# A change to a kernel

A Trainium2 kernel in raw Bass. Each change is traced through the code before it is run; then its result is given, and at the end why.

## The inputs

From the reference program:

~~~python
D_MODEL = 1024
BATCH = 1
SEQ = 256
DEPTH = 2
DEC_BATCH = 8
DEC_SEQ = 1
PAST_LEN = 2048
PAGE_SIZE = 128
D_MIX = D_MODEL
D_CONV = D_MIX // 2
D_LRU = D_MIX - D_CONV
N_LRU_HEADS = 8
LRU_HEAD_DIM = D_LRU // N_LRU_HEADS
SHORT_CONV_W = 3
LRU_CONV_W = 4
LRU_C = 8.0
D_IN = 3 * D_CONV + 2 * D_LRU
N_MEM = 256
N_MEM_HEADS = 4
MEM_HEAD_DIM = D_MODEL // N_MEM_HEADS
D_FF = 2816
N_EXPERTS = 8
TOP_K = 2
D_FF_EXPERT = 1408
N_DENSE = (DEPTH + 1) // 2
N_MOE = DEPTH // 2
EPS = 1e-6
kernel_name = 'hybrid_shortconv_rglru_xattn_moe_step'
~~~

The reference program's inputs, by name, type and shape:

~~~text
x_prompt: float32 [1, 256, 1024]
x_sample: float32 [8, 1, 1024]
state_shortconv: float32 [2, 8, 2, 512]
state_lru_conv: float32 [2, 8, 3, 512]
state_lru_h: float32 [2, 8, 512]
cache_mem_k: float32 [2, 8, 256, 4, 256]
cache_mem_v: float32 [2, 8, 256, 4, 256]
mem_prompt: float32 [1, 256, 1024]
norm_mix: float32 [2, 1024]
w_in: float32 [2, 1024, 2560]
w_short_conv: float32 [2, 3, 512]
w_lru_conv: float32 [2, 4, 512]
b_lru_conv: float32 [2, 512]
w_lru_a: float32 [2, 8, 64, 64]
b_lru_a: float32 [2, 512]
w_lru_x: float32 [2, 8, 64, 64]
b_lru_x: float32 [2, 512]
lru_lambda: float32 [2, 512]
norm_conv_out: float32 [2, 512]
norm_lru_out: float32 [2, 512]
w_mix_out: float32 [2, 1024, 1024]
norm_xattn: float32 [2, 1024]
norm_mem: float32 [2, 1024]
w_q: float32 [2, 1024, 1024]
w_k: float32 [2, 1024, 1024]
w_v: float32 [2, 1024, 1024]
w_o: float32 [2, 1024, 1024]
norm_ffn: float32 [2, 1024]
w_ff_gate: float32 [1, 1024, 2816]
w_ff_up: float32 [1, 1024, 2816]
w_ff_down: float32 [1, 2816, 1024]
w_router: float32 [1, 1024, 8]
w_moe_gate: float32 [1, 8, 1024, 1408]
w_moe_up: float32 [1, 8, 1024, 1408]
w_moe_down: float32 [1, 8, 1408, 1024]
norm_final: float32 [1024]
~~~

## The kernel

This version passes the check below. Parts that the changes do not touch are left out, as marked.

~~~python
import concourse.bass as bass
from concourse import mybir
from contextlib import ExitStack
import numpy as np
D = 1024
KT = D // 128
SEQ, DEC = 256, 8
T = SEQ + DEC
DEPTH = 2
G = 4
NZ = 20
MEM = 256
# ... lines 13 to 15 left out
E, FE = 8, 1408
FET = FE // 128
# ... lines 18 to 36 left out
CAPS = (96, 64)
SLOT0 = (0, CAPS[0])
SLOTS = sum(CAPS)
GRP = CAPS[0] // 32
HALF = 2
UPW, DNQ = FE // 4, D // 4
# ... lines 43 to 48 left out
def moe_rows(u):
    kind, _, j = moe_phase(u)
    return (3 * j, min(3, FET - 3 * j)) if kind == "down" else (2 * j, 2)
# ... lines 52 to 71 left out
def build(nc, x_in, mem_in, pk_in, dense_in, gu_in, down_in, moe_in, lru_in, router_in, cache_in,
# ... lines 73 to 77 left out
    with ctx:
# ... lines 79 to 110 left out
        def at(name, offset, shape, dt=f32):
            size = int(np.prod(shape[1:])) * (2 if dt == bf16 else 4)
            assert offset + size <= AREA * 4, name
            return nc.alloc_sbuf_tensor_at(name, shape, dt, offset=base + offset)
# ... lines 115 to 122 left out
        kts = [at(f"kt{i}", o, [128, KT, MEM]) for i, o in enumerate((24576, 16384))]
        vt = at("vt", 32768, [128, MT, D])
        z = at("z", 40960, [128, NZ, T])
        sq = at("sq", 40960, [128, KT, T])
        xc, rg, ig, av = (at(nm, 62080 + 4224 * i, [128, G, T]) for i, nm in enumerate(("xc", "rg", "ig", "av")))
        th = at("th", 40960, [128, G, T])
        hs = at("hs", 45184, [128, G, T])
        hf = at("hf", 71040, [128, KT, T])
        qt = at("qt", 40960, [128, KT, T])
        sq_d = at("sq_d", 71040, [128, KT, T])
        xq = at("xq", 61696, [128, 2, KT, T], f32r)
        qm = at("qm", 49408, [128, KT, DEC, 32])
        pr = [at(f"pr{i}", 57600 + 2048 * i, [128, 2, MEM]) for i in range(2)]
        ptr = [at(f"ptr{i}", 61696 + 2048 * i, [128, MT, SEQ]) for i in range(2)]
        ptm = at("ptm", 65792, [128, MT, HEADS, DEC, 32])
        ps_s = at("ps_s", 73984, [128, MEM])
        o_s = at("o_s", 75008, [128, D])
        h_hi = at("h_hi", 24576, [128, FFT, T], f32r)
        h_lo = at("h_lo", 47808, [128, FFT, T], f32r)
        sg = [at(f"sg{i}", 71040 + 1056 * i, [128, T]) for i in range(2)]
        hff = [at(f"hff{i}", 73152 + 1056 * i, [128, T]) for i in range(2)]
        dsc = at("dsc", 80512, [128, T])
        xb = at("xb", 49408, [128, 2, KT, T], f32r)
        xb_hi, xb_lo = xb[:, 0], xb[:, 1]
        xs = at("xs", 66304, [128, KT, 2 * DEC], f32r)
        ht = at("ht", 0, [128, 2, 2, D], f32r)
        hts = at("hts", 16384, [128, D], f32r)
# ... lines 150 to 161 stand in the diff
        rw = at("rw", 25600, [128, KT, E])
        iot_i = at("iot_i", 34080, [128, 128], i32)
        wsum = at("wsum", 34592, [128, E])
        top = at("top", 34688, [128, 3, 8])
        topi = at("topi", 34784, [128, 3, 8], u32)
        topf = at("topf", 34880, [128, 3, 8])
        m1 = at("m1", 80576, [128, 3, E])
        m2 = at("m2", 80672, [128, 3, E])
        msk = at("msk", 35168, [128, 3, E], bf16)
        gt = at("gt", 80768, [128, 3, 4])
        tri = at("tri", 35296, [128, 128], bf16)
        one_b = at("one_b", 35552, [128, 128], bf16)
        cnt = at("cnt", 80832, [128, 8])
        valid = at("valid", 35840, [128, 3, E])
        one_8 = at("one_8", 35936, [128, 128], bf16)
        tri_8 = at("tri_8", 36192, [128, 128], bf16)
        rtk = at("rtk", 80864, [128, 3])
        rsk = at("rsk", 80896, [128, 3])
        slot_vs = at("slot_v", 80928, [128, 2, 2, 2])
        strip_vs = at("strip_v", 80960, [128, 2, GRP, 2])
        iot = at("iot", 79488, [128, 128])
        moved = at("moved", 76032, [128, E, E])
        moves = at("moves", 76288, [128, 3, E, E])
        load = at("load", 77056, [128, E])
        loads = at("loads", 77088, [128, E])
        place_u = at("place_u", 77120, [128, E], u32)
# ... lines 188 to 194 left out
        ps = ctx.enter_context(nc.psum_tensor("ps", [128, 8, 512], f32))
# ... lines 196 to 232 left out
        oh_ready, ga_mm, ga_cp, oht_mm, oht_cp, small_mm, small_cp = (sem(n) for n in (
# ... lines 234 to 266 left out
        def gather_bank(g):
            return (2, 5, 6, 7)[g]
# ... lines 269 to 279 left out
        def over_pair(row):
            w = row.shape[-1]
            return row[:].unsqueeze(1).to_broadcast([128, 2, w])
# ... lines 283 to 393 left out
        def _(pool):
# ... lines 395 to 421 left out
            for l in range(DEPTH):
# ... lines 423 to 427 left out
                for m in range(2):
                    for half in range(2):
                        q = slice(64 * half, 64 * half + 64)
# ... lines 431 to 450 left out
                if l == DEPTH - 1:
# ... lines 452 to 459 left out
                    pool.memset(hts[:].bitcast(f32), 0.0).then_inc(consts, 1)
                    pool.memset(sel[:].bitcast(f32), 0.0).then_inc(consts, 1)
# ... lines 462 to 472 left out
                if l:
                    for j in range(4):
# ... lines 475 to 481 left out
                        elif j == 1:
# ... lines 483 to 487 left out
        def _(act):
# ... lines 489 to 495 left out
            def hi_of(off, k, s):
                c, w = halves(k)[s]
                m = 2 * k + s
                act.activation(whi[m % 4][:, 0:w], raw[:, k % RAWS, c:c + w], ACT.Copy).then_inc(hi_done, 1)
# ... lines 500 to 514 left out
            def norm_hi(name, src, dst, ks=range(0, KT, 2)):
                for k in ks:
                    act.wait_ge(n_h, nh_of(name, k + 2))
                    act.activation(dst[:, k:k + 2], src(k), ACT.Copy).then_inc(n_hi, 1)
            def stage_hi(name, dst, k):
                act.activation(dst[:, k], x[:, k], ACT.Copy, scale=stage_gain(name, k)).then_inc(x_h, 1)
            def mem_hi(l, ks):
                for k in ks:
                    c = PK["g_mem"] + k
                    act.activation(m_hi[:, k], memn[:, k], ACT.Copy, scale=pk[:, l, c:c + 1]).then_inc(m_h, 1)
# ... lines 525 to 529 left out
            def attn_hi(l, h):
                act.wait_ge(ov_mm, HEADS * l + h + 1)
                act.activation(a_hi[:, HT * h:HT * h + 2, 0:SEQ], ps[:, 2 + h % 2, :].rearrange(
                    "p (a t) -> p a t", a=2), ACT.Copy).then_inc(at_hi, 1)
# ... lines 534 to 536 left out
            act.activation(whi[0][:, 0:DW // 2], raw[:, 0, 0:DW // 2], ACT.Copy).then_inc(hi_done, 1)
# ... lines 538 to 554 left out
            for l in range(DEPTH):
# ... lines 556 to 568 left out
                def mem_col():
                    act.wait_ge(rc_mm, 1)
                    act.activation(rcol[:], ps[:, 6, 0:4], ACT.Copy).then_inc(rc_cp, 1)
# ... lines 572 to 594 left out
                def short_conv_base():
                    act.wait_ge(cx_done, l + 1)
                    for t in range(G):
                        act.activation(z[:, ZX + t], z[:, ZC + t], ACT.Copy,
# ... lines 599 to 617 left out
                def valued(j, body=None):
                    def run():
# ... lines 620 to 623 left out
                        for t in range(MT):
                            ins = act.activation(vt[:, t, j * 256:j * 256 + 256], ps[:, 2 * (k % 2) + t, 0:256],
                                                 ACT.Copy, scale=rcol[:, 2 * t:2 * t + 1])
# ... lines 627 to 682 left out
                for g in range(2):
                    act.activation(a_hi[:, :, SEQ + 4 * g:SEQ + 4 * g + 4], sample_out(g), ACT.Copy).then_inc(at_hi, 1)
# ... lines 685 to 697 left out
                def token_major(j):
                    c = slice(256 * j, 256 * j + 256)
                    b = (4, 5, 6) if j < 3 else (7, 1, 0)
                    for t in range(2):
                        act.wait_ge(tk_mm, 3 * j + t + 1)
                        act.activation(ht[:, t, :, c], ps[:, b[t], :].rearrange("p (h c) -> p h c", h=2),
                                       ACT.Copy).then_inc(tk_cp, 1)
                    act.wait_ge(tk_mm, 3 * j + 3)
                    act.activation(hts[0:2 * DEC, c], ps[0:2 * DEC, b[2], 0:256], ACT.Copy).then_inc(tk_cp, 1)
# ... lines 707 to 751 left out
            def gathered(n, groups, w):
                for g in groups:
                    act.wait_ge(ga_mm, n * 4 + (g + 1))
                    act.activation(xg[:, 2 * g:2 * g + 2, 0:w], ps[:, gather_bank(g), 0:2 * SLOTS].rearrange(
                        "p (a c) -> p a c", a=2)[:, :, 0:w], ACT.Copy).then_inc(ga_cp, 1)
            act.wait_ge(g_in, 1)
            act.activation(gt[:, :, 1], gt[:, :, 0], ACT.Exp).then_inc(g_exp, 1)
            gathered(0, (0, 1), CAPS[0])
# ... lines 760 to 762 left out
            with act.Fori(0, rounds) as r:
                for p in range(4):
# ... lines 765 to 776 left out
                    def hidden_out(e):
                        for t0, t1, b in ((0, 5, 6), (10, 11, 5)):
                            act.wait_ge(hx_mm, it * 6 + (3 * e + (1 if t0 == 0 else 3)))
                            act.activation(hx[e][:, t0:t1], ps[:, b, 0:(t1 - t0) * CAPS[0]].rearrange(
                                "p (a c) -> p a c", c=CAPS[0])[:, :, 0:CAPS[e]], ACT.Copy).then_inc(hx_cp, 1)
                    def y_hi():
                        act.wait_ge(moe_used, it * PAIR_CHUNKS + 20)
                        b = y_banks(0)[0]
                        act.activation(a_hi[0:CAPS[0], 0:3, 0:DNQ],
                                       ps[0:CAPS[0], b:b + 2, :].rearrange("p b (q c) -> p (b q) c", c=DNQ)[:, 0:3],
                                       ACT.Copy, scale=slot_vs[0:CAPS[0], p % 2, 0, 0:1]).then_inc(y_h, 1)
                    def y_hi_moved():
                        act.wait_ge(y_t, it + 1)
                        act.activation(a_hi[0:CAPS[0], 3, 0:DNQ], yt[0:CAPS[0]], ACT.Copy).then_inc(y_h, 1)
                    def y_hi_halves():
                        act.wait_ge(moe_used, it * PAIR_CHUNKS + 24)
                        b = y_banks(1)[0]
                        for h in range(HALF):
                            q = slice(64 * h, 64 * h + 64)
                            act.activation(a_hi[q, 4 + 2 * h:6 + 2 * h, 0:DNQ],
                                           ps[q, b, :].rearrange("p (q c) -> p q c", c=DNQ), ACT.Copy,
                                           scale=slot_vs[q, p % 2, 1, 0:1]).then_inc(y_h, 1)
                    if p == 0:
                        gathered(it, (2, 3), SLOTS)
                    gate(0)
                    if p == 0:
                        act.wait_ge(small_mm, r + 1)
                        act.activation(xg[:, 0:4, SLOT0[1]:SLOTS], ps[:, 7, 0:4 * CAPS[1]].rearrange("p (k c) -> p k c", k=4),
                                       ACT.Copy).then_inc(small_cp, 1)
                    hidden_out(0)
                    gate(1)
# ... lines 808 to 816 stand in the diff
            for j in range(2):
                act.wait_ge(scat_add, rounds * 32 + (2 * j + 2))
                square(sq_f[:, 2 * j:2 * j + 2], x[:, 2 * j:2 * j + 2])
            for k in range(4, KT):
                act.wait_ge(scat_add, rounds * 32 + (k + 1))
                square(sq_f[:, k], x[:, k])
            act.wait_ge(n_ss, order["fin"] + 1)
            act.activation(rt[:, 0:QT], ps[:, 0, 0:QT], ACT.Sqrt, bias=epsb[:, 0:1], scale=1.0 / D).then_inc(n_rt, 1)
            for k in range(4, KT):
                c = PK["g_fin"] + k
                act.activation(hf[:, k], x[:, k], ACT.Copy, scale=pk[:, 0, c:c + 1]).then_inc(fin_g, 1)
        @block.vector
        def _(dve):
            chain = Chain(dve, dve_c)
            def col(l, name, i):
                c = PK[name] + i
                return pk[:, l, c:c + 1]
            def lo(off, k, s):
                c, w = halves(k)[s]
                m = 2 * k + s
                dve.wait_ge(hi_done, off * 2 + (m + 1))
                dve.tensor_tensor(wlo[m % 4][:, 0:w], raw[:, k % RAWS, c:c + w], whi[m % 4][:, 0:w].bitcast(f32),
                                  ALU.subtract).then_inc(lo_done, 1)
            def banks(k, w):
                b = 2 * (k % 2)
                return ps[:, b:b + 2, 0:w]
            def step(off, k, read, extra=None, first=None, split=True, late=False):
# ... lines 844 to 913 left out
            def keys(l, j, k):
                return dve.tensor_tensor(kts[l][:, 2 * j:2 * j + 2], banks(k, MEM), over_pair(rstm), ALU.mult)
            for l in range(DEPTH):
# ... lines 917 to 996 left out
                def scaled_in(j):
                    return lambda: dve.tensor_tensor(z[:, 2 * j:2 * j + 2, :], banks(IN + j, T), over_pair(rstd), ALU.mult)
# ... lines 999 to 1021 left out
                def add_x(k, j):
                    return dve.tensor_tensor(x[:, 2 * j:2 * j + 2], x[:, 2 * j:2 * j + 2], banks(k, T), ALU.add)
# ... lines 1024 to 1037 left out
                for j in range(4):
                    step(0, Q + j, lambda: dve.scalar_tensor_tensor(
                        out=qt[:, 2 * j:2 * j + 2], in0=banks(Q + j, T), scalar=1.0 / 16, in1=over_pair(rstd),
# ... lines 1041 to 1111 left out
                for j in range(4):
                    if l:
                        beside = None if j == 3 else lambda: stage_lo("ffn1", xb_hi, xb_lo, (2 * j, 2 * j + 1))
                    elif j < 2:
# ... lines 1116 to 1119 left out
                    if l and j == 0:
# ... lines 1121 to 1123 left out
                        dve.tensor_tensor(wr[:, :, 0:E], rw[:], pk[:, 1, c:c + KT].unsqueeze(2).to_broadcast(
                            [128, KT, E]), ALU.mult).then_inc(wr_ready, 1)
                    if l and j == 1:
                        dve.wait_ge(consts, 14)
                        chain(dve.tensor_copy(iot[:], iot_i[:]))
# ... lines 1129 to 1135 left out
                        chain(dve.scalar_tensor_tensor(
                            out=numb[:], in0=iot[:, 0:E].unsqueeze(1).to_broadcast([128, 3, E]), scalar=1.0,
# ... lines 1138 to 1140 left out
                        for t in range(2):
                            chain(dve.tensor_copy(sel[:, t, 0:128], ident[:]))
                        dve.tensor_copy(sel[0:DEC, 2, 0:128], ident[0:DEC]).then_inc(sel_id, 1)
# ... lines 1144 to 1180 left out
            dve.wait_ge(lg_mm, 2)
            chain(dve.tensor_copy(lg[0:64, 0:T], ps[0:64, 7, 0:T]))
            dve.tensor_copy(lg[0:64, T:T + DEC], ps[0:64, 7, SEQ:T]).then_inc(lg_cp, 1)
            stage_lo("ffn1", xb_hi, xb_lo, (6,))
            dve.wait_ge(lt_mm, 1)
            lt = ps[:, 1, 0:3 * E].rearrange("p (i e) -> p i e", e=E)
            for i in range(3):
                chain(dve.max(top[:, i], lt[:, i]))
            chain.wait()
            for i in range(3):
                chain(dve.max_index(topi[:, i], top[:, i], lt[:, i]))
            chain.wait()
            chain(dve.tensor_copy(topf[:], topi[:]))
            chain.wait()
            for c, m in ((0, m1), (1, m2)):
                chain(dve.tensor_tensor(m[:], numb[:], topf[:, :, c:c + 1].to_broadcast([128, 3, E]), ALU.is_equal))
            chain.wait()
            dve.tensor_tensor(msk[:], m1[:], m2[:], ALU.add).then_inc(rk_in, 1)
            stage_lo("ffn1", xb_hi, xb_lo, (7,))
            chain(dve.tensor_tensor(gt[:, :, 2], top[:, :, 1], top[:, :, 0], ALU.subtract))
            dve.wait_ge(rk_mm, 1)
            dve.wait_ge(rk_in, 1)
            chain(dve.scalar_tensor_tensor(out=load[:, 1:E], in0=ps[:, 3, 1:E], scalar=float(E), in1=iot[:, 1:E],
                                           op0=ALU.mult, op1=ALU.add))
            chain(dve.scalar_tensor_tensor(out=rk_e[:], in0=ps[:, 2, 0:3 * E].rearrange("p (i e) -> p i e", i=3),
                                           scalar=1.0, in1=msk[:], op0=ALU.add, op1=ALU.mult))
# ... lines 1207 to 1213 stand in the diff
            for r in (1, 2):
                chain(dve.tensor_scalar(cnt[:, 4 * r - 4:4 * r - 3], ps[:, 3, 0:1], CAPS[0] * r + 0.5, None, ALU.is_gt))
                for e in range(2):
                    chain(dve.tensor_scalar(cnt[:, 4 * r - 3 + e:4 * r - 2 + e], loads[:, 3 * e:3 * e + 1],
                                            E * (CAPS[e] * r + 1) - 0.5, None, ALU.is_gt))
            dve.wait_ge(tok_rt, 2)
            chain(dve.reciprocal(rsk[:, 0:2], rtk[:, 0:2]))
            chain(dve.reciprocal(rsk[0:DEC, 2:3], rtk[0:DEC, 2:3]))
            chain.wait()
            for r in (1, 2):
                chain(dve.tensor_reduce(cnt[:, 4 * r - 1:4 * r], cnt[:, 4 * r - 4:4 * r - 1], AX.X, ALU.max))
            chain(dve.tensor_copy(place[:, 1:4, 0], place_u[:, 0:3]))
            chain(dve.tensor_copy(place[:, :, 1], place_u[:, 3:7]))
            chain(dve.tensor_tensor(gt[:, 0:2, 0], gt[:, 0:2, 2], rsk[:, 0:2], ALU.mult))
            dve.tensor_tensor(gt[0:DEC, 2, 0:1], gt[0:DEC, 2, 2:3], rsk[0:DEC, 2:3], ALU.mult).then_inc(g_in, 1)
            chain.wait()
            chain(dve.scalar_tensor_tensor(out=cnt[:, 0:1], in0=cnt[:, 3:4], scalar=1.0, in1=cnt[:, 7:8], op0=ALU.add,
                                           op1=ALU.add))
            placed = place[:].rearrange("p a e -> p (a e)")
            chain(dve.tensor_tensor(moved[:], placed.unsqueeze(2).to_broadcast([128, E, E]),
                                    iot[:, 0:E].unsqueeze(1).to_broadcast([128, E, E]), ALU.is_equal))
            chain.wait()
            dve.tensor_copy(cnt_i[:, 0:1], cnt[:, 0:1]).then_inc(rounds_known, 1)
            chain(dve.tensor_scalar(cnt_i[:, 1:2], cnt[:, 0:1], 4.0, -1.0, ALU.mult, ALU.add))
            def in_places(dst, src):
                chain(dve.tensor_tensor(moves[:], src.unsqueeze(2).to_broadcast([128, 3, E, E]),
                                        moved[:].unsqueeze(1).to_broadcast([128, 3, E, E]), ALU.mult))
                chain.wait()
                chain(dve.tensor_reduce(dst, moves[:], AX.X, ALU.add))
                chain.wait()
            in_places(rk[:, :, 3], rk_e[:])
            rks = rk[:].rearrange("p i r e -> p i (r e)")
# ... lines 1246 to 1261 stand in the diff
            dve.wait_ge(g_exp, 1)
            chain(dve.tensor_scalar(gt[:, :, 2], gt[:, :, 1], 1.0, None, ALU.add))
            chain(dve.tensor_copy(place_i[:].rearrange("p (r e) -> p r e", e=E), placed.unsqueeze(1).to_broadcast([128, 3, E])))
            chain.wait()
            chain(dve.reciprocal(gt[:, :, 3], gt[:, :, 2]))
            chain.wait()
            chain(dve.tensor_tensor(gt[:, :, 2], gt[:, :, 1], gt[:, :, 3], ALU.mult))
            chain(dve.tensor_tensor(m1[:], m1[:], gt[:, :, 3:4].to_broadcast([128, 3, E]), ALU.mult))
            chain.wait()
            chain(dve.tensor_tensor(m2[:], m2[:], gt[:, :, 2:3].to_broadcast([128, 3, E]), ALU.mult))
            chain.wait()
            dve.tensor_tensor(comb_e[:], m1[:], m2[:], ALU.add).then_inc(route, 1)
            dve.wait_ge(route, 1)
            in_places(comb[:, :, 0:E], comb_e[:])
            dve.wait_ge(sel_id, 1)
            for w, i in ((128, slice(0, 2)), (DEC, slice(2, 3))):
                hi = sel[0:w, i, 128:128 + E]
                chain(dve.tensor_copy(hi, comb[0:w, i, 0:E]))
                chain(dve.tensor_copy(sel[0:w, i, 128 + 2 * E], rsk[0:w, i]))
            chain.wait()
            for w, i in ((128, slice(0, 2)), (DEC, slice(2, 3))):
                hi, lw = sel[0:w, i, 128:128 + E], sel[0:w, i, 128 + E:128 + 2 * E]
                chain(dve.tensor_tensor(lw, comb[0:w, i, 0:E], hi.bitcast(f32), ALU.subtract))
                ins = dve.tensor_tensor(sel[0:w, i, 129 + 2 * E], rsk[0:w, i], sel[0:w, i, 128 + 2 * E].bitcast(f32),
                                        ALU.subtract)
                if w == DEC:
# ... lines 1288 to 1294 left out
            def slot_values(n, pair, banks):
                slot_v, strip_v, turned_in = slot_vs[:, pair % 2], strip_vs[:, pair % 2], oht[:, pair % 2]
                dve.wait_ge(oht_mm, n + 1)
                for u, w in ((0, CAPS[0]), (1, 2 * CAPS[1])):
                    got = ps[0:w, banks[u], 0:3 * SEL].rearrange("p (i c) -> p i c", c=SEL)
                    both = got[:, :, 128:128 + 2 * E].rearrange("p i (h c) -> p i h c", c=E)
                    dve.tensor_reduce(slot_v[0:w, u, 0:1], both[:, :, :, 2 * pair + u:2 * pair + u + 1], AX.XYZ, ALU.add)
# ... lines 1302 to 1304 left out
                dve.tensor_copy(strip_v[0:CAPS[0]], slot_v[0:CAPS[0], 0].unsqueeze(1).to_broadcast([CAPS[0], GRP, 2]))
# ... lines 1306 to 1308 left out
                for u, w in ((0, CAPS[0]), (1, 2 * CAPS[1])):
                    got = ps[0:w, banks[u], 0:3 * SEL].rearrange("p (i c) -> p i c", c=SEL)
# ... lines 1311 to 1314 left out
            with dve.Fori(0, rounds) as r:
                for p in range(4):
                    it = r * 4 + p
                    def hidden(e):
# ... lines 1319 to 1330 left out
                        else:
                            for a in range(HALF):
                                dve.wait_ge(m_silu, it * (GRP + HALF) + (GRP + a + 1))
                                for h in range(HALF):
                                    q, c = slice(64 * h, 64 * h + 64), UPW * (2 * h + a)
# ... lines 1336 to 1339 left out
                    def hidden_out(e):
                        dve.wait_ge(hx_mm, it * 6 + (3 * e + 2))
                        dve.tensor_copy(hx[e][:, 5:10], ps[:, 7, 0:5 * CAPS[0]].rearrange(
                            "p (a c) -> p a c", c=CAPS[0])[:, :, 0:CAPS[e]]).then_inc(hx_cp, 1)
                    def y_move(a):
                        b = y_banks(0)
                        return dve.tensor_scalar(yt[32 * a:32 * a + 32],
                                                 ps[96:128, b[a // 2], DNQ * (a % 2):DNQ * (a % 2) + DNQ],
                                                 strip_v[96:128, a, 0:1], None, ALU.mult)
                    def y_out():
# ... lines 1350 to 1353 left out
                        dve.wait_ge(y_h, it * 4 + 1)
                        dve.scalar_tensor_tensor(
                            out=a_lo[0:96, 0:3, 0:DNQ],
                            in0=ps[0:96, b:b + 2, :].rearrange("p b (q c) -> p (b q) c", c=DNQ)[:, 0:3],
                            scalar=slot_v[0:96, 0, 0:1], in1=a_hi[0:96, 0:3, 0:DNQ].bitcast(f32),
                            op0=ALU.mult, op1=ALU.subtract).then_inc(y_l, 1)
                        y_move(2).then_inc(y_t, 1)
                        dve.wait_ge(y_h, it * 4 + 2)
                        dve.tensor_tensor(a_lo[0:96, 3, 0:DNQ], yt[0:96], a_hi[0:96, 3, 0:DNQ].bitcast(f32),
                                          ALU.subtract).then_inc(y_l, 1)
                    def y_out_halves():
                        b = y_banks(1)[0]
                        for h in range(HALF):
                            q, o = slice(64 * h, 64 * h + 64), slice(64 - 64 * h, 128 - 64 * h)
                            dve.wait_ge(y_h, it * 4 + (3 + h))
                            dve.scalar_tensor_tensor(
                                out=a_hi[o, 4 + 2 * h:6 + 2 * h, 0:DNQ],
                                in0=ps[q, b, :].rearrange("p (q c) -> p q c", c=DNQ), scalar=slot_v[q, 1, 0:1],
                                in1=a_hi[q, 4 + 2 * h:6 + 2 * h, 0:DNQ].bitcast(f32),
                                op0=ALU.mult, op1=ALU.subtract).then_inc(y_l, 1)
                    def scattered(it, last):
                        for f in range(KT):
                            dve.wait_ge(scat_mm, it * 8 + (f + 1))
                            dve.tensor_tensor(x[:, f], x[:, f], ps[:, scatter_bank(f, last), 0:T], ALU.add)\
                                .then_inc(scat_add, 1)
                    slot_v, strip_v = slot_vs[:, p % 2], strip_vs[:, p % 2]
                    if p:
# ... lines 1381 to 1389 stand in the diff
                        slot_values(it + 1, p + 1, (6, 7))
                    hidden(1)
                    hidden_out(1)
                    y_out()
                    y_out_halves()
                scattered(r * 4 + 3, True)
            dve.wait_ge(n_rt, order["fin"] + 1)
            dve.reciprocal(rstd[:, 0:QT], rt[:, 0:QT]).then_inc(fin_r, 1)
            dve.wait_ge(fin_spread, 1)
            for k in range(4):
                dve.scalar_tensor_tensor(out=hf[:, k].rearrange("p (g c) -> p g c", c=QT),
                                         in0=x[:, k].rearrange("p (g c) -> p g c", c=QT), scalar=col(0, "g_fin", k),
                                         in1=ps[:, 4:8, 0:QT], op0=ALU.mult, op1=ALU.mult).then_inc(n_h, 1)
            for k in (4, 6):
                dve.wait_ge(fin_g, k - 2)
                both = hf[:, k:k + 2].rearrange("p k (g c) -> p k g c", c=QT)
                dve.tensor_tensor(both, both, ps[:, 4:8, 0:QT].unsqueeze(1).to_broadcast([128, 2, 4, QT]),
                                  ALU.mult).then_inc(n_h, 2)
        @block.tensor
        def _(pe):
            def mm3(out, w_hi, w_lo, m_hi_, m_lo_, first, last):
                pe.matmul(out, w_hi, m_hi_, start=first, stop=False)
                pe.matmul(out, w_hi, m_lo_, start=False, stop=False)
                return pe.matmul(out, w_lo, m_hi_, start=False, stop=last)
            def chunk(off, k, body):
                if not isinstance(off, int) or k >= 2:
                    pe.wait_ge(evac, off + (k - 1))
# ... lines 1417 to 1452 left out
            def values(k, s):
                h = (2 * k + s) % 4
                for t in range(MT):
                    for i in range(4 * s, 4 * s + 4):
                        m = slice(t * 128, t * 128 + 128)
                        w = slice((i - 4 * s) * 256, (i - 4 * s) * 256 + 256)
# ... lines 1459 to 1492 left out
            def token_major(j):
# ... lines 1494 to 1496 left out
                elif j < 3:
                    pe.wait_ge(tk_cp, 3 * j)
                b = token_banks(j)
                for t in range(2):
                    c = slice(128 * t, 128 * t + 128)
                    for part, src in enumerate((xb_hi, xb_lo)):
                        for a in range(2):
                            last = pe.transpose(ps[:, b[t], 256 * part + 128 * a:256 * part + 128 * a + 128],
# ... lines 1505 to 1688 left out
                    folded_sum("ffn0", sq)
                    first_chunk(GU0, stage_in("ffn0"), a_hi, a_lo, T)
                    chunks(GU0 + 1, 20, by_a)
                    chunk(0, GU0 + 21, by_a)
                    for j in range(8):
                        chunk(0, DOWN0 + j, down)
            logits(3)
            for i in range(3):
                pe.matmul(ps[:, 2, 0:128], ident[:], ones[:], start=True, stop=True)
            pe.wait_ge(lg_cp, 1)
            pe.wait_ge(wr_ready, 2)
            for i in range(3):
                last = pe.matmul(ps[:, 1, i * E:(i + 1) * E], lg[0:64, 128 * i:128 * i + 128], wsum[0:64], start=True,
                                 stop=True)
            last.then_inc(lt_mm, 1)
            token_major(2)
            pe.wait_ge(n_fold, FOLDED.index("ffn1") + 1)
            for i, (c0, w) in enumerate(TT):
                last = pe.matmul(ps[0:w, 0, 2 * i:2 * i + 2], sq[:, 0, c0:c0 + w], ones[:, 0:2], start=True, stop=True)
            last.then_inc(tok_ss, 1)
            pe.wait_ge(rk_in, 1)
            for i in range(3):
                for j in range(i + 1):
                    below = (tri_8 if i == 2 else tri) if j == i else one_b
                    pe.matmul(ps[:, 2, i * E:(i + 1) * E], below[:], msk[:, j], start=j == 0, stop=j == i)
            for j in range(3):
# ... lines 1715 to 1728 stand in the diff
                for k in range(4):
                    f = slice(k * 128, k * 128 + 128)
# ... lines 1731 to 1744 stand in the diff
            pe.wait_ge(tk_cp, 9)
            gather_group(0)
            gather_group(1)
            pe.wait_ge(rounds_known, 1)
            rounds = pe.value_load(cnt_i[0:1, 0:1], min_val=1, max_val=3)
            with pe.Fori(0, rounds) as r:
                for p in range(4):
                    it = r * 4 + p
                    def moe_chunk(u):
# ... lines 1754 to 1760 stand in the diff
                            pe.wait_ge(scat_add, it * 8 + 8)
                        elif u == 8:
                            pe.wait_ge(m_silu, it * (GRP + HALF) + GRP)
                            if p == 0:
                                pe.wait_ge(small_cp, r + 1)
                        elif u == 12:
                            pe.wait_ge(hm_done, it * 2 + 1)
                            pe.wait_ge(hx_cp, it * 6 + 3)
                        elif u == 16:
                            pe.wait_ge(m_silu, it * (GRP + HALF) + (GRP + HALF))
                        elif u == 20:
                            if p < 3:
                                pe.wait_ge(oht_cp, it * 2 + 4)
                            pe.wait_ge(hm_done, it * 2 + 2)
                            pe.wait_ge(hx_cp, it * 6 + 6)
                        pe.wait_ge(moe_full[u % MOE_SLOTS], it * 48 + 16 * (u // MOE_SLOTS + 1))
                        w = moe_slot(u % MOE_SLOTS)
                        k0, count = moe_rows(u)
                        span, n, depth = (D, DNQ, FET) if kind == "down" else (FE, UPW, KT)
                        for i in range(count):
                            k = k0 + i
                            for a in range((GRP, HALF)[e]):
                                for g in range(4):
                                    if e == 0:
                                        t, c = (32 * g, n * a) if g < GRP else (32 * a, n * GRP)
                                    else:
                                        t, c = 32 * (g % 2), n * (2 * (g // 2) + a)
                                    c += i * span
                                    q = slice(32 * g, 32 * g + 32)
                                    if kind == "down":
                                        out = ps[q, y_banks(e)[a // 2], n * (a % 2):n * (a % 2) + n]
# ... lines 1792 to 1798 stand in the diff
                        last.then_inc(moe_used, 1)
                    def turn(e):
                        pe.wait_ge(hm_done, it * 2 + (e + 1))
                        pe.wait_ge(oht_cp, it * 2 + (2 if e == 0 or p == 3 else 4))
                        for t0, t1, b in ((0, 5, 6), (5, 10, 7), (10, 11, 5)):
                            for f in range(t0, t1):
                                w = CAPS[0]
                                last = pe.transpose(ps[:, b, (f - t0) * w:(f - t0) * w + w],
                                                    hm[0:w, f * 128:f * 128 + 128], ident[0:w, 0:w])
                            last.then_inc(hx_mm, 1)
                    def scatter_large(f, bank, turned_in):
                        w = slice((f % 2) * 128, (f % 2) * 128 + 128)
                        for j, part in enumerate((a_hi, a_lo)):
                            pe.matmul(ps[:, bank, 0:T], y_part(part, 0, f // 2)[0:96, w], turned_in[0:96, 0], start=j == 0,
                                      stop=False)
                    def scatter_small(f, bank, turned_in):
                        w = slice((f % 2) * 128, (f % 2) * 128 + 128)
# ... lines 1816 to 1822 stand in the diff
                                pe.wait_ge(scat_add, it * 8 + (f + 5))
                            scatter_large(f, scatter_bank(f, False), oht[:, p % 2])
                            scatter_small(f, scatter_bank(f, False), oht[:, p % 2])
                    def scatter_end(it, p):
                        pe.wait_ge(y_l, it * 4 + 2)
                        for f in range(7):
                            if f == 2:
                                pe.wait_ge(ga_cp, it * 4 + 6)
                            scatter_large(f, scatter_bank(f, True), oht[:, p % 2])
                        for f in range(KT):
                            if f == 0:
                                pe.wait_ge(y_l, it * 4 + 3)
                            elif f == 4:
                                pe.wait_ge(y_l, it * 4 + 4)
                            elif f == 7:
                                scatter_large(f, scatter_bank(f, True), oht[:, p % 2])
                            scatter_small(f, scatter_bank(f, True), oht[:, p % 2])
                    for u in range(PAIR_CHUNKS):
                        if p == 0 and u == 0:
                            pe.wait_ge(scat_add, it * 8 + 8)
                            pe.wait_ge(tk_cp, 12)
                        moe_chunk(u)
                        if p == 0 and u == 0:
                            pe.wait_ge(oh_ready, it + 2)
                        if p == 0 and u < 2:
# ... lines 1848 to 1854 stand in the diff
                            scatter(r * 4 + (p - 1), p - 1)
                        if u == 9:
# ... lines 1857 to 1868 stand in the diff
                            gather_group(1)
                scatter_end(r * 4 + 3, 3)
            pe.wait_ge(n_rt, order["fin"])
            for k in range(KT):
                pe.wait_ge(n_sq, sq_of("fin", k // 2 + 1 if k < 4 else k - 1))
                for g in range(4):
                    last = pe.matmul(ps[32 * g:32 * g + 32, 0, 0:QT], ones[:, 0:32], sq_f[:, k, QT * g:QT * g + QT],
                                     start=k == 0, stop=k == KT - 1, skip_group_check=True)
            last.then_inc(n_ss, 1)
            pe.wait_ge(shared, 1)
            pe.wait_ge(fin_r, 1)
            for g in range(4):
                q = slice(32 * g, 32 * g + 32)
                last = pe.matmul(ps[:, 4 + g, 0:QT], share[q], rstd[q, 0:QT], start=True, stop=True)
            last.then_inc(fin_spread, 1)
def kernel(**inputs):
    import concourse.bacc as bacc
    from concourse.bass_utils import run_bass_kernel_spmd as run
    a = {k: np.asarray(v) for k, v in inputs.items()}
    c = np.ascontiguousarray
    def rows(w, k):
        return w.reshape(*w.shape[:-2], k, 128, w.shape[-1]).swapaxes(-3, -2)
    def dense(w):
        n = w.shape[1] // 256
        return rows(w, KT).reshape(128, KT, n, 256).transpose(2, 0, 1, 3).reshape(n, 128, DW)
    def slabs(w):
        return dense(w).reshape(-1, 128, KT, 2, 128).swapaxes(2, 3).reshape(-1, 128, DW)
# ... lines 1896 to 1920 left out
    mats = [rows(a[k][0], n) for k, n in (("w_moe_gate", KT), ("w_moe_up", KT), ("w_moe_down", FET))]
    moe = np.zeros((E, 12, 128, CW), np.float32)
    for u in (*range(8), *range(16, 20)):
        k0, count = moe_rows(u)
        part = mats[moe_chunk_of(u) // 4][:, :, k0:k0 + count]
        moe[:, moe_chunk_of(u), :, 0:moe_width(u)] = part.reshape(E, 128, moe_width(u))
# ... lines 1927 to 1945 left out
    def part(name, n):
        return s[:, OC[name]:OC[name] + n]
    return (c(y[None, 0:SEQ]), c(y[SEQ:T, None]), c(part("p_sc", 2)[:, None]), c(part("p_lc", 3)[:, None]),
            c(part("p_h", 1)), c(k_mem), c(v_mem),
            c(part("s_sc", 16).reshape(DEPTH, 2, DEC, 512).swapaxes(1, 2)),
            c(part("s_lc", 24).reshape(DEPTH, 3, DEC, 512).swapaxes(1, 2)), c(part("s_h", 8)))
~~~

## The check

Each version is built for the chip and then run in the instruction-level simulator with its race detector on. The run must end, and the outputs must be finite and agree with the reference within bounds. A version can fail by a data race, a semaphore race, a deadlock, NaN or inf, wrong values, a read of memory that it has not written, or a refusal by the build. The simulator fills memory that was never written with NaN and refuses most reads of bytes that still belong to an earlier tile.

## Change 1, to the kernel above

~~~diff
--- before.py
+++ after.py
@@ -150,12 +150,13 @@
         sel = at("sel", 20480, [128, 3, SEL], f32r)
         wr = at("wr", 24576, [128, KT, 32])
         xg = at("xg", 24576, [128, KT, SLOTS])
-        oh = at("oh", 38656, [128, 3, SLOTS + CAPS[1]], f32r)
-        oht = at("oht", 41984, [128, 2, 2, T], f32r)
+        oh = at("oh", 38656, [128, 3, 2, SLOTS + CAPS[1]], f32r)
+        oht = at("oht", 44032, [128, 2, 2, T], f32r)
         sgm = at("sgm", 30720, [128, GRP, UPW])
         hm = at("hm", 48960, [128, FE])
-        hx = [at(f"hx{e}", 63040 + 4224 * e, [128, FET, CAPS[e]]) for e in range(2)]
-        yt = at("yt", 71488, [128, DNQ])
+        hx = [at(f"hx{e}", 68992 + 4224 * e, [128, FET, CAPS[e]]) for e in range(2)]
+        xg_two = at("xg_two", 54592, [128, KT, 2 * SLOTS])
+        yt = at("yt", 22272, [128, DNQ])
         sq_f = at("sq_f", 54592, [128, KT, T])
         lg = at("lg", 36448, [128, 3 * 128])
         numb = at("numb", 37984, [128, 3, E])
@@ -808,9 +809,13 @@
                     hidden_out(1)
                     y_hi()
                     y_hi_moved()
-                    if p < 3:
+                    if p == 0:
+                        for f in range(KT):
+                            act.wait_ge(ga_mm, it * 4 + (f + 5))
+                            act.activation(xg_two[:, f], ps[:, gather_bank(f % 4), 0:2 * SLOTS], ACT.Copy).then_inc(ga_cp, 1)
+                    elif p == 2:
                         gathered(it + 1, range(4), SLOTS)
-                    else:
+                    elif p == 3:
                         gathered(it + 1, (0, 1), CAPS[0])
                     y_hi_halves()
             load_table(ACT.Sqrt)
@@ -1207,7 +1212,7 @@
             chain.wait()
             chain(dve.max(loads[:], load[:]))
             dve.scalar_tensor_tensor(
-                out=oh[:, :, 0:CAPS[0]], in0=iot[:, 0:CAPS[0]].unsqueeze(1).to_broadcast([128, 3, CAPS[0]]), scalar=1.0,
+                out=oh[:, :, 0, 0:CAPS[0]], in0=iot[:, 0:CAPS[0]].unsqueeze(1).to_broadcast([128, 3, CAPS[0]]), scalar=1.0,
                 in1=rk_e[:, :, 0:1].to_broadcast([128, 3, CAPS[0]]), op0=ALU.add, op1=ALU.is_equal).then_inc(oh_ready, 1)
             chain.wait()
             chain(dve.max_index(place_u[:], loads[:], load[:]))
@@ -1246,16 +1251,16 @@
             def round_ranks(r):
                 for e in range(2):
                     chain(dve.tensor_scalar(rk[:, :, r, e:E:2], rk[:, :, 3, e:E:2], -1.0 - CAPS[e] * r, None, ALU.add))
-            def one_hot(n, e):
+            def one_hot(n, e, pair=0):
                 c = slice(2 * n + e, 2 * n + e + 1) if isinstance(n, int) else bass.ds(n * 2 + e, 1)
                 w, copies = CAPS[e], e + 1
                 return dve.tensor_tensor(
-                    oh[:, :, SLOT0[e]:SLOT0[e] + w * copies].rearrange("p i (h c) -> p i h c", c=w),
+                    oh[:, :, pair % 2, SLOT0[e]:SLOT0[e] + w * copies].rearrange("p i (h c) -> p i h c", c=w),
                     iot[:, 0:w].unsqueeze(1).unsqueeze(1).to_broadcast([128, 3, copies, w]),
                     rks[:, :, c].unsqueeze(3).to_broadcast([128, 3, copies, w]), ALU.is_equal)
-            def one_hots(n):
-                one_hot(n, 0)
-                one_hot(n, 1).then_inc(oh_ready, 1)
+            def one_hots(n, pair):
+                one_hot(n, 0, pair)
+                one_hot(n, 1, pair).then_inc(oh_ready, 1)
             chain(dve.tensor_scalar(rk[:, :, 0], rk[:, :, 3], -1.0, None, ALU.add))
             chain.wait()
             one_hot(0, 1).then_inc(oh_ready, 1)
@@ -1381,9 +1386,11 @@
                         scattered(r * 4 + (p - 1), False)
                     else:
                         slot_values(it, 0, (3, 4))
+                        one_hots(it + 1, 1)
                         dve.wait_ge(small_mm, r + 1)
-                    dve.wait_ge(ga_mm, it * 4 + 4)
-                    one_hots(it + 1)
+                    if p != 1:
+                        dve.wait_ge(ga_mm, it * 4 + 4)
+                        one_hots(it + (2 if p == 0 else 1), (p + 2 if p == 0 else p + 1) % 4)
                     hidden(0)
                     hidden_out(0)
                     if p < 3:
@@ -1715,14 +1722,14 @@
                 last = pe.matmul(ps[:, 3, 0:E], (one_8 if j == 2 else one_b)[:], msk[:, j], start=j == 0, stop=j == 2)
             last.then_inc(rk_mm, 1)
             token_major(3)
-            def gather_group(g, w=CAPS[0]):
+            def gather_group(g, w=CAPS[0], pair=0):
                 for a in range(2):
                     f = slice((2 * g + a) * 128, (2 * g + a) * 128 + 128)
                     out = ps[:, gather_bank(g), a * SLOTS:a * SLOTS + w]
                     for part in range(2):
                         for i in range(2):
-                            pe.matmul(out, ht[:, i, part, f], oh[:, i, 0:w], start=i == 0 and part == 0, stop=False)
-                    last = pe.matmul(out, hts[:, f], oh[:, 2, 0:w], start=False, stop=True)
+                            pe.matmul(out, ht[:, i, part, f], oh[:, i, pair % 2, 0:w], start=i == 0 and part == 0, stop=False)
+                    last = pe.matmul(out, hts[:, f], oh[:, 2, pair % 2, 0:w], start=False, stop=True)
                 last.then_inc(ga_mm, 1)
             def gather_small():
                 w, c = CAPS[1], SLOT0[1]
@@ -1731,14 +1738,21 @@
                     out = ps[:, 7, k * w:k * w + w]
                     for part in range(2):
                         for i in range(2):
-                            pe.matmul(out, ht[:, i, part, f], oh[:, i, c:c + w], start=i == 0 and part == 0, stop=False)
-                    last = pe.matmul(out, hts[:, f], oh[:, 2, c:c + w], start=False, stop=True)
+                            pe.matmul(out, ht[:, i, part, f], oh[:, i, 0, c:c + w], start=i == 0 and part == 0, stop=False)
+                    last = pe.matmul(out, hts[:, f], oh[:, 2, 0, c:c + w], start=False, stop=True)
                 last.then_inc(small_mm, 1)
-            def slots(banks):
+            def gather_two(k):
+                f = slice(k * 128, k * 128 + 128)
+                out = ps[:, gather_bank(k % 4), 0:2 * SLOTS].rearrange("p (h c) -> p h c", h=2)
+                for part in range(2):
+                    for i in range(2):
+                        pe.matmul(out, ht[:, i, part, f], oh[:, i, :, 0:SLOTS], start=i == 0 and part == 0, stop=False)
+                pe.matmul(out, hts[:, f], oh[:, 2, :, 0:SLOTS], start=False, stop=True).then_inc(ga_mm, 1)
+            def slots(banks, pair):
                 for u, w in ((0, CAPS[0]), (1, 2 * CAPS[1])):
                     for i in range(3):
                         last = pe.matmul(ps[0:w, banks[u], i * SEL:i * SEL + SEL],
-                                         oh[:, i, SLOT0[u]:SLOT0[u] + w], sel[:, i], start=i == 0, stop=i == 2,
+                                         oh[:, i, pair % 2, SLOT0[u]:SLOT0[u] + w], sel[:, i], start=i == 0, stop=i == 2,
                                          skip_group_check=True)
                 last.then_inc(oht_mm, 1)
             pe.wait_ge(oh_ready, 1)
@@ -1754,7 +1768,9 @@
                         kind, e, j = moe_phase(u)
                         if u == 0 and p:
                             pe.wait_ge(y_l, r * 16 + (4 * p - 2))
-                        if u < 4:
+                        if u < 4 and p == 1:
+                            pe.wait_ge(ga_cp, it * 4 + (2 * u + 2))
+                        elif u < 4:
                             pe.wait_ge(ga_cp, it * 4 + (u + 1))
                         elif u == 4:
                             pe.wait_ge(oht_cp, it * 2 + 2)
@@ -1792,7 +1808,8 @@
                                         tokens = hx[e][:, k, t:t + 32]
                                     else:
                                         out = ps[q, a + (GRP if kind == "up" else 0), 0:n]
-                                        tokens = xg[:, k, SLOT0[e] + t:SLOT0[e] + t + 32]
+                                        c0 = (0, SLOTS, 0, 0)[p] + SLOT0[e] + t
+                                        tokens = (xg, xg_two, xg_two, xg)[p][:, k, c0:c0 + 32]
                                     last = pe.matmul(out, tokens, w[:, c:c + n],
                                                      start=k == 0 and (kind != "down" or a != 1), stop=k == depth - 1,
                                                      skip_group_check=True)
@@ -1816,7 +1833,7 @@
                         pe.matmul(ps[:, bank, 0:T], y_part(a_hi, 1, f // 2)[:, w], turned_in[:, 1], start=False,
                                   stop=True).then_inc(scat_mm, 1)
                     def scatter(it, p):
-                        pe.wait_ge(ga_cp, it * 4 + 7)
+                        pe.wait_ge(ga_cp, it * 4 + (12 if p == 0 else 7))
                         pe.wait_ge(y_l, it * 4 + 4)
                         for f in range(KT):
                             if f >= 4:
@@ -1848,7 +1865,7 @@
                             gather_group(u + 2, SLOTS)
                         if p == 0 and u == 2:
                             pe.wait_ge(comb_ready, 1)
-                            slots((3, 4))
+                            slots((3, 4), 0)
                         if p == 0 and u == 6:
                             gather_small()
                         if p and u == 1:
@@ -1857,12 +1874,19 @@
                             turn(0)
                         if u == 12 and p < 3:
                             pe.wait_ge(oh_ready, it + 3)
-                            slots((6, 7))
+                            slots((6, 7), p + 1)
                         if u == 17:
                             turn(1)
-                        if u == 20 and p < 3:
+                        if p == 0 and u in (20, 21):
+                            if u == 20:
+                                pe.wait_ge(oh_ready, it + 4)
+                            for f in range(4 * (u - 20), 4 * (u - 20) + 4):
+                                if u == 21:
+                                    pe.wait_ge(ga_cp, it * 4 + (f + 1))
+                                gather_two(f)
+                        if u == 20 and p == 2:
                             for g in range(4):
-                                gather_group(g, SLOTS)
+                                gather_group(g, SLOTS, 3)
                         if u == 20 and p == 3:
                             pe.wait_ge(oh_ready, it + 3)
                             gather_group(0)
~~~

### Trace

1. The hunks, in diff order.
 - Buffers: `oh` gains a two-wide axis, `oht` moves to 44032, `hx` to 68992, `yt` to 22272; `xg_two` is new at 54592.
 - ACT, end of pair: p=0 makes eight `xg_two` copies from banks 2,5,6,7 (`ga_mm`, `ga_cp`); p=1 none; p=2 four; p=3 two.
 - DVE: the first one-hot goes to slot 0; `one_hot`/`one_hots` take a pair; at p=0 two `one_hots`, at p=1 none.
 - PE: `gather_group`, `gather_small` and `slots` index the slot; `gather_two` is new.
 - PE waits: `moe_chunk` at p=1 waits `ga_cp` at `2 * u + 2`; tokens come from `xg` or `xg_two`; `scatter` for p=0 waits +12; gathers go at u=20 and 21.

2. Buffer bytes. `oh` is 3·2·224·4 = 5376, so 38656..44032, where `oht` starts. `oht` is 4224, ending at 48256, below `hm` at 48960. `hm` ends at 54592. `xg_two` is 8·320·4 = 10240, ending at 64832. `hx[0]` is 68992..73216, `hx[1]` 73216..76032, where `moved` starts. `yt` is 22272..23296; `sel` starts at 20480 and, with SEL at least 146, needs at least 1752 bytes (22232). `SEL` itself and the buffers of lines 188 to 194 are left out. No overlap of simultaneous use shows in the printed declarations.

3. Older tenants of moved bytes. The first `oh` write for i=2 now lands at 42240..42624, inside `sq[:,1]`. Could the "ffn1" fold still use it? PE waits `n_fold`, reads `sq[:, 0, ...]`, then later increments `rk_mm`; DVE waits `rk_mm` before that write. `xg_two` covers part of `xb`; ACT writes it only after `ga_mm` 5, behind the PE's token transposes. `sq_f` overlays `xg_two`, but ACT waits on final `scat_add` counts, long after p=2 read it. These close.

4. `oh_ready` counts, first round. Two increments precede the loop. p=0 gives 3 and 4, p=2 gives 5, p=3 gives 6. PE waits 2 at u=0, 3 at p=0 u=12, 4 at p=0 u=20, 4 at p=1 u=12, 5 at p=2 u=12, 6 at p=3 u=20. Round two starts at it=4 and waits 6. All counts meet.

5. Are `oh` slots overwritten too early? At p=0 slot 0 takes pair 2 after `oht_mm` (in `slot_values`), `small_mm` and `ga_mm` 4, which cover its three readers. At p=2 slot 1 takes pair 3 after `ga_mm` 2·4+4 = 12, the last `gather_two`. At p=3 slot 0 takes the next pair 0 after `ga_mm` 16, behind pair 2's `slots`. Slot 1 at the next p=0 is covered by the wait of 16 at p=3. Safe.

6. Layout of `gather_two`. `oh[:, i, :, 0:SLOTS]` is [128, 2, 160], 320 columns, 1280 bytes in one 2 KiB bank. Half 0 is slot 0 (pair 2), half 1 is slot 1 (pair 1). `c0 = (0, SLOTS, 0, 0)[p]` gives SLOTS for p=1 and 0 for p=2, the right halves. Columns 0:160 of both slots are written by the two `one_hot` calls.

7. `ga_mm`/`ga_cp` totals. Four per count for it=0, then 8 make 12, p=2 makes 16, p=3 adds 2. ACT's waits for `gather_two` are 5..12. `scatter_end` at it=3 waits 18, reached by p=3's two copies. No deadlock at u=21: it waits `ga_cp` 5..8, ACT's first four copies, which need `ga_mm` 5..8 (the gathers at u=20), `y_hi` (moe_used 20) and `y_hi_moved` (`y_t` from DVE `y_out`), none depending on u=21.

8. Banks inside `gather_two`. f=0..3 go to 2,5,6,7 after `moe_chunk(20)`; f=4..7 go to 2,5,6,7 again after `ga_cp` 5..8. So each bank is copied before its second use within the gather. On leaving u=21 the PE has seen `ga_cp` 8, that is copies f=0..3. The copies of f=4..7 bring it to 9..12.

9. Is bank 2 free when p=1 starts? At p=1, u=0, it=1: `pe.wait_ge(ga_cp, it * 4 + (2 * u + 2))` is 6. That was already met at u=21. It proves f=0 and f=1 are copied, the tokens of k=0,1, but not f=4, which stands in bank 2 and needs 9. In the old code the wait was `it * 4 + 1`, group 0, which is bank 2's only tenant.

10. What does chunk 0 write? `out = ps[q, a + (GRP if kind == "up" else 0), 0:n]`, a in 0..2, with q over all four quadrants. `moe_phase` is left out, yet at p=0 u=4 waits `oht_cp`, the readers of banks 3 and 4, and u=8 waits GRP silus, so u=0..3 are the large expert's gate in banks 0, 1 and 2. The a=2 matmuls, with `start=k == 0`, therefore overwrite bank 2, which still holds the sums for xg_two[:, 4].

11. Does another wait cover it? At u=0 and p=1 there is `y_l` at r*16+2: DVE's two `y_out` increments, which depend on `y_h` 1 and 2. ACT posts those before the eight copies. `y_l` 3 would need `y_hi_halves`, which comes after the copies, but is not asked. `moe_full` is the weight load, which no printed line ties to ACT's copies. u=22 and u=23 show no ACT wait in the printed code. `scatter(r*4+0, 0)` asks `ga_cp` 12, but at u=1, after chunk 0. So ACT's read of bank 2 for f=4 and the PE's write are unordered.

12. Severity. The Trainium skill's PSUM page says that TensorE writing and ScalarE reading one bank and quadrant at once is a collision, to be guarded by semaphore by bank. ACT may in practice be ahead after two weight chunks, yet nothing makes that so. Banks 5, 6 and 7 are safe: `scatter` at u=1 waits `ga_cp` 12 before the PE next writes any of them.

13. Weighing: slots, halves, counts and printed byte ranges hold. The missing order on bank 2 between the copy of f=4 and gate chunk 0 of pair 1 occurs in every round and is independent of values. A race detector working on semaphore order should report it first; wrong values would follow only if the copy were actually late. The forecast is a data race.

Verdict before the run: it fails with a data race (chance of passing: 12 in 100).

### Result

The version failed with a data race.

~~~text
PsumBankConflict: PSUM bank conflict (core 0): PE WRITE(ps) and the earlier Activation READ(ps) both use PSUM bank 2, partitions 0-31, and nothing orders them: the earlier instruction is Activation instruction #464 and engine PE is only synchronized with Activation instructions through #463.
Prior Instruction I-2038 : ACT Activation wait:S[gather_mm]>=R[Activation_tmp_2035] out=[dt.float32@xg_two_110_set+1280:[[2560, 128], [1, 320]]] in=[dt.float32@ps_set+1024:[[4096, 128], [1, 320]], 0, 1, 0] func=ActivationFunctionType.Copy  update:S[gather_copied]++1
Current Instruction I-9447 :  PE Matmult out=[dt.float32@ps_set+1024:[[4096, 32], [1, 352]]] in=[dt.float32@raw_set+6848:[[12288, 128], [1, 352]], dt.float32@xg_two_110_set+160:[[2560, 128], [1, 32]]] start_tensor_calc=True stop_tensor_calc=False tile_size=(128, 32) tile_position=(0, 0) 
~~~

## Trying a fix

Steps 9 to 11 found it. Output offset 1280 is 4 * 320, so Activation #464 is the f=4 copy; #463, f=3, gave `ga_cp` 8. The PE write is pair 1's chunk 0, a=2. Its wait must reach 9, hence at least 5 beyond `it * 4`.

~~~diff
--- before.py
+++ after.py
@@ -1770,5 +1770,5 @@
                             pe.wait_ge(y_l, r * 16 + (4 * p - 2))
                         if u < 4 and p == 1:
-                            pe.wait_ge(ga_cp, it * 4 + (2 * u + 2))
+                            pe.wait_ge(ga_cp, it * 4 + max(5, 2 * u + 2))
                         elif u < 4:
                             pe.wait_ge(ga_cp, it * 4 + (u + 1))
~~~

At u=0 the wait becomes 9 in the first round, after the copy of f=4 from bank 2; u=1 to 3 keep 8, 10 and 12. Each round adds 16, so later rounds match. All eight gathers are issued by u=21, and the copies need nothing from pair 1, so no deadlock follows. The remaining risk is a hidden fault in left-out lines, such as the end of `sel` against `yt`; printed counts hold, so passing is likely. Chance of passing: 85 in 100.

The patched version passed the check.

The patch cures the fault by asking for the f=4 copy. The run confirms this in the simulator, but the patched version was not run on a chip. It gives up the overlap of that copy with chunk 0's matmuls into banks 0 and 1. The forecast's "u=1 to 3 keep 8, 10 and 12" is false: u=1 now asks 4 + 5 = 9, which u=0 already met. The forecast's doubt about `sel` rested on left-out lines.

## Why change 1 failed

The deciding rule comes from the Trainium skill's PSUM page: TensorE and ScalarE in one bank and quadrant need a semaphore between them. Before change 1, group 0 was the only gather into bank 2 at the end of a pair, and `it * 4 + (u + 1)` waited for its copy. On a chip nothing orders the pair either; if they overlap, that page gives a collision error and wrong read data. Whether the two overlap in time on a chip was not tested.

The trace in hindsight. The forecast of the first run was right, by the right cause. Steps 9 to 11 decided it, and they hold.

Step 10 inferred the phase of u=0..3 from neighbouring waits, because `moe_phase` is left out; the message's write to bank 2 at p=1 agrees with it. Steps 2 and 11 also touched left-out lines, namely `SEL` and the buffers of lines 188 to 194, and the weight loads. The patched version passed with the layout, slots and counts of steps 2 to 7 unchanged, so the check found no fault in them.

To carry over. When a batched gather refills each PSUM bank twice, check that the next writer of each bank waits for the copy of the bank's last tenant, and not only for the copies whose data it consumes.
